# A change to a kernel

A Trainium2 kernel in Tile. Each change is traced through the code before it is run; then its result is given, and at the end why.

## The inputs

From the reference program:

~~~python
D_MODEL = 1024
BATCH = 1
SEQ = 1024
DEPTH = 2
F32 = jnp.float32
N_MIXERS = 4
GRID_W = 64
MEM_LEN = 256
NORM_EPS = 1e-6
ATT_HEADS = 16
ATT_KV_HEADS = 4
ATT_HEAD_DIM = D_MODEL // ATT_HEADS
ATT_Q_W = ATT_HEADS * ATT_HEAD_DIM
ATT_KV_W = ATT_KV_HEADS * ATT_HEAD_DIM
ROPE_THETA = 10000.0
WINDOW = 128
ATT_BLOCK = 128
NA_ROWS_MAX = 8
NA_COLS = 16
NA_QCOLS = 16
NA_KCOLS = NA_QCOLS + NA_COLS
X_HEADS = 4
X_HEAD_DIM = 128
X_W = X_HEADS * X_HEAD_DIM
HG_KEY_DIM = 128
HG_HEADS = D_MODEL // HG_KEY_DIM
HG_VAL_DIM = D_MODEL // HG_HEADS
HG_W = HG_HEADS * HG_KEY_DIM
HG_CHUNK = 16
SSM_INNER = 2 * D_MODEL
SSM_HEAD_DIM = 64
SSM_HEADS = SSM_INNER // SSM_HEAD_DIM
SSM_GROUPS = 8
SSM_HEADS_PER_GROUP = SSM_HEADS // SSM_GROUPS
SSM_STATE = 128
SSM_CONV = 5
SSM_CHUNK = 64
SSM_CONV_DIM = SSM_INNER + 2 * SSM_GROUPS * SSM_STATE
D_FF = 2816
FFN_CONV = 3
A_IN_W = ATT_Q_W + 2 * ATT_KV_W + X_W
B_IN_W = 5 * HG_W + X_W
D_IN_W = ATT_Q_W + 2 * ATT_KV_W + X_W
~~~

The reference program's inputs, by name, type and shape:

~~~text
x: float32 [1, 1024, 1024]
mem: float32 [1, 256, 1024]
norm_g: float32 [2, 4, 1024]
mem_norm_g: float32 [1024]
w_mem_kv: float32 [2, 1024, 1024]
a_w_in: float32 [1, 1024, 2048]
a_sink: float32 [1, 16]
a_w_out: float32 [1, 1536, 1024]
b_w_in: float32 [1, 1024, 5632]
b_lb_logits: float32 [2, 2, 1024]
b_norm_g: float32 [1, 1024]
b_w_out: float32 [1, 1536, 1024]
c_w_in: float32 [0, 1024, 6720]
c_conv_w: float32 [0, 5, 4096]
c_conv_b: float32 [0, 4096]
c_dt_bias: float32 [0, 2, 32]
c_a_log: float32 [0, 2, 32]
c_d: float32 [0, 32]
c_norm_g: float32 [0, 2048]
c_w_out: float32 [0, 2560, 1024]
d_w_in: float32 [0, 1024, 2048]
d_rpb: float32 [0, 16, 15, 31]
d_w_out: float32 [0, 1536, 1024]
ffn_w_in: float32 [2, 1024, 5632]
ffn_conv_w: float32 [2, 3, 2816]
ffn_conv_b: float32 [2, 2816]
ffn_w_out: float32 [2, 2816, 1024]
~~~

## The kernel

This version passes the check below. Parts that the changes do not touch are left out, as marked.

~~~python
import numpy as np
import concourse.bass as bass
import concourse.tile as tile
from concourse import mybir
F32 = mybir.dt.float32
F32R = mybir.dt.float32r
BF16 = mybir.dt.bfloat16
U8 = mybir.dt.uint8
AF = mybir.ActivationFunctionType
ALU = mybir.AluOpType
AX = mybir.AxisListType
PSUM = bass.MemoryType.PSUM
DRAM = bass.MemoryType.DRAM
P = 128
T = 1024
D = 1024
NT = T // P
KT = D // P
NF = 22
EPS = 1e-6
XSCALE = float(np.float32(128.0 ** -0.5))
NEG = -1e30
RING = 5
STAGE = 2
def build(tc, A, out, stop_after=None, dbg=None):
    nc = tc.nc
    act, dve, pool, pe = nc.scalar, nc.vector, nc.gpsimd, nc.tensor
    bc = lambda ap, shape: ap.to_broadcast(shape)
    dram = tc.alloc_tile_pool(name="dram", bufs=1, space=DRAM)
    oT = [dram.tile([12, P, T], F32, name=f"oT{l}") for l in range(2)]
    h1d = [dram.tile([T, D], F32, name=f"h1d{l}") for l in range(2)]
    h2d = dram.tile([T, D], F32, name="h2d")
    cp = tc.alloc_tile_pool(name="const", bufs=1)
    stg = tc.alloc_tile_pool(name="stage", bufs=STAGE)
    ring = tc.alloc_tile_pool(name="ring", bufs=RING)
    up = tc.alloc_tile_pool(name="uT", bufs=1)
    ident = cp.tile([P, P], F32, name="ident")
    nc.sync.dma_start(ident, A["ident"])
    nhalf = cp.tile([P, 8], F32, name="nhalf")
    pool.memset(nhalf, -0.5)
    uh = up.tile([P, KT, T], F32R, name="uh")
    ul = up.tile([P, KT, T], F32R, name="ul")
    def wunit(src, n=1024):
        st = stg.tile([P, 1024], F32, tag="st", name="st")
        h = ring.tile([P, 1024], F32R, tag="wh", name="wh")
        l = ring.tile([P, 1024], F32R, tag="wl", name="wl")
        nc.sync.dma_start(st[:, :n], src)
        act.copy(h[:, :n], st[:, :n])
        dve.tensor_tensor(l[:, :n], st[:, :n], h[:, :n].bitcast(F32), op=ALU.subtract)
        return h, l
    def mm3(o, ah, al, bh, bl, first, last):
        pe.matmul(o, ah, bh, start=first, stop=False)
        pe.matmul(o, ah, bl, start=False, stop=False)
        pe.matmul(o, al, bh, start=False, stop=last)
    def split(h, l, src):
        act.copy(h, src)
        dve.tensor_tensor(l, src, h.bitcast(F32), op=ALU.subtract)
    def rstd_of(pl, ss, n, count, tag):
        ms = pl.tile([P, n], F32, tag=tag + "ms", name=tag + "ms")
        dve.tensor_scalar(ms, ss, 1.0 / count, EPS, op0=ALU.mult, op1=ALU.add)
        rs = pl.tile([P, n], F32, tag=tag + "rs", name=tag + "rs")
        pool.tensor_tensor(rs, ms, nhalf[:, :n], op=ALU.pow)
        return rs
    def sumsq(pl, src, ss, tag="junk"):
        j = pl.tile([P, 1024], BF16, tag=tag, bufs=1, name=tag)
        n = src.shape[-1]
        act.activation(j[:, :n], src, AF.Square, accum_out=ss)
    def grow(pl, src_row, name):
        g = pl.tile([P, D], F32, tag=name, bufs=1, name=name)
        nc.sync.dma_start(g, src_row.to_broadcast([P, D]))
        return g
    def norm_T(pl, pst, src, g, dh, dl, t, tag="n"):
        ss = pl.tile([P, 1], F32, tag=tag + "ss", name=tag + "ss")
        sumsq(pl, src, ss)
        rs = rstd_of(pl, ss, 1, D, tag)
        u = pl.tile([P, D], F32, tag=tag + "u", name=tag + "u")
        dve.scalar_tensor_tensor(u, src, rs[:, 0:1], g, op0=ALU.mult, op1=ALU.mult)
        for b in range(2):
            ps = pst.tile([P, 4, P], F32, tag="pt", name="pt")
            for k in range(4):
                pe.transpose(ps[:, k, :], u[:, (4 * b + k) * P:(4 * b + k + 1) * P], ident)
            split(dh[:, 4 * b:4 * b + 4, t * P:(t + 1) * P],
                  dl[:, 4 * b:4 * b + 4, t * P:(t + 1) * P], ps)
    def memory_kv(l, kp, tp, pst, psb):
        mh = tp.tile([P, KT, 256], F32R, bufs=1, name="mh")
        ml = tp.tile([P, KT, 256], F32R, bufs=1, name="ml")
        g = grow(tp, A["mem_norm_g"], "gm")
        for t in range(2):
            mt = tp.tile([P, D], F32, tag="x", bufs=3, name="memt")
            nc.sync.dma_start(mt, A["mem"][t * P:(t + 1) * P, :])
            norm_T(tp, pst, mt, g, mh, ml, t)
        kmh = kp.tile([P, 4, 256], F32R, name="kmh")
        kml = kp.tile([P, 4, 256], F32R, name="kml")
        vmh = kp.tile([P, 2, 512], F32R, name="vmh")
        vml = kp.tile([P, 2, 512], F32R, name="vml")
        for h in range(4):
            wh, wl = wunit(A["wmk"][l, h])
            ps = psb.tile([P, 512], F32, tag="pb", name="pb")
            for k in range(KT):
                c = slice(k * P, (k + 1) * P)
                mm3(ps[:, :256], wh[:, c], wl[:, c], mh[:, k, :], ml[:, k, :], k == 0, k == KT - 1)
            split(kmh[:, h, :], kml[:, h, :], ps[:, :256])
        pv = [psb.tile([P, 512], F32, tag="pb", name="pb") for _ in range(2)]
        for u in range(4):
            wh, wl = wunit(A["wmv"][l, u])
            for i in range(2):
                k = 2 * u + i
                c = slice(i * 512, (i + 1) * 512)
                for t in range(2):
                    m = slice(t * P, (t + 1) * P)
                    mm3(pv[t], mh[:, k, m], ml[:, k, m], wh[:, c], wl[:, c], k == 0, k == KT - 1)
        for t in range(2):
            split(vmh[:, t, :], vml[:, t, :], pv[t])
        return kmh, kml, vmh, vml
    def cross(l, kv, wp, pst, psb):
        kmh, kml, vmh, vml = kv
        for h in range(4):
            wh, wl = wunit(A["wxq"][l, h])
            for b in range(2):
                ps = psb.tile([P, 512], F32, tag="pb", name="pb")
                for k in range(KT):
                    c = slice(k * P, (k + 1) * P)
                    m = slice(b * 512, (b + 1) * 512)
                    mm3(ps, wh[:, c], wl[:, c], uh[:, k, m], ul[:, k, m], k == 0, k == KT - 1)
                xh = wp.tile([P, 512], F32R, tag="xh", name="xh")
                xl = wp.tile([P, 512], F32R, tag="xl", name="xl")
                split(xh, xl, ps)
                pt = [wp.tile([P, 4, 256], F32, tag="xp", name="xp")]
                sums = wp.tile([P, 4], F32, tag="xsum", name="xsum")
                nm = wp.tile([P, 4], F32, tag="xnm", name="xnm")
                rd = wp.tile([P, 4], F32, tag="xrd", name="xrd")
                for i in range(2):
                    s = psb.tile([P, 2, 256], F32, tag="pb", name="pb")
                    for j in range(2):
                        m = slice((2 * i + j) * P, (2 * i + j + 1) * P)
                        mm3(s[:, j, :], xh[:, m], xl[:, m], kmh[:, h, :], kml[:, h, :], True, True)
                    e = slice(2 * i, 2 * i + 2)
                    dve.reduce_max(nm[:, e], s, axis=AX.X)
                    dve.tensor_scalar_mul(nm[:, e], nm[:, e], -XSCALE)
                    for j in range(2):
                        q = 2 * i + j
                        act.activation(pt[0][:, q, :], s[:, j, :], AF.Exp, bias=nm[:, q:q + 1],
                                       scale=XSCALE, accum_out=sums[:, q:q + 1])
                dve.reciprocal(rd, sums)
                for q in range(4):
                    pool.tensor_scalar_mul(pt[0][:, q, :], pt[0][:, q, :], rd[:, q:q + 1])
                po = psb.tile([P, 512], F32, tag="pb", name="pb")
                for m in range(2):
                    tp = pst.tile([P, 4, P], F32, tag="pt", name="pt")
                    for q in range(4):
                        pe.transpose(tp[:, q, :], pt[0][:, q, m * P:(m + 1) * P], ident)
                    ph = wp.tile([P, 512], F32R, tag="xph", name="xph")
                    pl = wp.tile([P, 512], F32R, tag="xpl", name="xpl")
                    split(ph, pl, tp.rearrange("p a b -> p (a b)"))
                    hd = slice(h * P, (h + 1) * P)
                    mm3(po, vmh[:, m, hd], vml[:, m, hd], ph, pl, m == 0, m == 1)
                ot = wp.tile([P, 512], F32, tag="xo", name="xo")
                act.copy(ot, po)
                nc.sync.dma_start(oT[l][8 + h, :, b * 512:(b + 1) * 512], ot)
    def window():
        ap_ = tc.alloc_tile_pool(name="attn", bufs=2, reuse_waits="tile")
        psp = tc.alloc_tile_pool(name="aps", bufs=1, space=PSUM, reuse_waits="tile")
        cos = ap_.tile([P, NT, 32], F32, bufs=1, name="cos")
        sin = ap_.tile([P, NT, 2, 32], F32, bufs=1, name="sin")
        wmask = ap_.tile([P, 384], F32, bufs=1, name="wmask")
        sk = ap_.tile([P, 16], F32, bufs=1, name="sk")
        sk8 = ap_.tile([P, 16], F32, bufs=1, name="sk8")
        nc.sync.dma_start(cos, A["cos"])
        nc.sync.dma_start(sin, A["sin"])
        nc.sync.dma_start(wmask, A["wmask"])
        nc.sync.dma_start(sk, A["a_sink"].to_broadcast([P, 16]))
        dve.tensor_scalar_mul(sk8, sk, 8.0)
        c4 = lambda ap: ap.rearrange("p (h a c) -> p h a c", a=2, c=32)
        def proj(g):
            us = [wunit(A["wqkv"][g, u], 768) for u in range(4)]
            qs = [ap_.tile([P, T], F32R, tag="qs", bufs=6, name="qs") for _ in range(4)]
            kh = ap_.tile([P, T], F32R, tag="kh", name="kh")
            kl = ap_.tile([P, T], F32R, tag="kl", name="kl")
            v = ap_.tile([P, NT, P], F32R, tag="v", name="v")
            for b in range(2):
                tps = None
                rqs = []
                for tt in range(4):
                    t = 4 * b + tt
                    ps = psp.tile([P, 384], F32, tag="pj", bufs=2, name="pj")
                    for k in range(KT):
                        wh, wl = us[k // 2]
                        c = slice((k % 2) * 384, (k % 2 + 1) * 384)
                        m = slice(t * P, (t + 1) * P)
                        mm3(ps, uh[:, k, m], ul[:, k, m], wh[:, c], wl[:, c], k == 0, k == KT - 1)
                    t1 = ap_.tile([P, 320], F32, tag="t1", name="t1")
                    t2 = ap_.tile([P, 320], F32, tag="t2", name="t2")
                    rq = ap_.tile([P, 384], F32, tag="rq", bufs=5, name="rq")
                    cb = bc(cos[:, t, :].unsqueeze(1).unsqueeze(1), [P, 5, 2, 32])
                    sb = bc(sin[:, t, :, :].unsqueeze(1), [P, 5, 2, 32])
                    dve.tensor_tensor(c4(t1), c4(ps[:, :320]), cb, op=ALU.mult)
                    dve.tensor_tensor(c4(t2), c4(ps[:, :320])[:, :, ::-1, :], sb, op=ALU.mult)
                    pool.tensor_tensor(rq[:, :320], t1, t2, op=ALU.add)
                    pool.tensor_tensor(rq[:, 320:], t1[:, 256:], t2[:, 256:], op=ALU.add)
                    act.copy(v[:, t, :64], ps[:, 320:])
                    dve.tensor_tensor(v[:, t, 64:], ps[:, 320:], v[:, t, :64].bitcast(F32), op=ALU.subtract)
                    rqs.append(rq)
                hs = slice(b * 512, (b + 1) * 512)
                for w in range(3):
                    tp = psp.tile([P, 4, P], F32, tag="pt", bufs=2, name="pt")
                    for tt in range(4):
                        pe.transpose(tp[:, tt, :], rqs[tt][:, w * P:(w + 1) * P], ident)
                    tp = tp.rearrange("p a b -> p (a b)")
                    if w == 2:
                        split(kh[:, hs], kl[:, hs], tp)
                    else:
                        lo, hi = slice(0, 64), slice(64, 128)
                        q0, q1 = qs[2 * w], qs[2 * w + 1]
                        act.copy(q0[lo, hs], tp[lo])
                        dve.tensor_tensor(q0[hi, hs], tp[lo], q0[lo, hs].bitcast(F32), op=ALU.subtract)
                        act.copy(q1[hi, hs], tp[hi])
                        dve.tensor_tensor(q1[lo, hs], tp[hi], q1[hi, hs].bitcast(F32), op=ALU.subtract)
            return qs, kh, kl, v
        def attend(g, qkv):
            qs, kh, kl, v = qkv
            for b in range(2):
                o = ap_.tile([64, 4, 512], F32, tag="o", bufs=1, name="o")
                for nn in range(4):
                    n = 4 * b + nn
                    lo, hi = max(n - 1, 0), min(n + 2, NT)
                    w = (hi - lo) * P
                    mo = (lo - (n - 1)) * P
                    sm = ap_.tile([P, 4, 384], F32, tag="sm", name="sm")
                    st = {x: ap_.tile([P, 4], F32, tag=x, name=x) for x in ("mx", "nm", "es", "su", "rd")}
                    for j in range(4):
                        s = psp.tile([P, 384], F32, tag="ps", bufs=2, name="ps")
                        m = slice(n * P, (n + 1) * P)
                        pe.matmul(s[:, :w], qs[j][:, m], kh[:, lo * P:hi * P], start=True, stop=False)
                        pe.matmul(s[:, :w], qs[j][:, m], kl[:, lo * P:hi * P], start=False, stop=True)
                        hd = 4 * g + j
                        dve.tensor_tensor_reduce(out=sm[:, j, :w], in0=s[:, :w], in1=wmask[:, mo:mo + w],
                                                 scale=1.0, scalar=sk8[:, hd:hd + 1], op0=ALU.add, op1=ALU.max,
                                                 accum_out=st["mx"][:, j:j + 1])
                    dve.tensor_scalar_mul(st["nm"], st["mx"], -0.125)
                    dve.tensor_tensor(st["es"], sk[:, 4 * g:4 * g + 4], st["nm"], op=ALU.add)
                    act.activation(st["es"], st["es"], AF.Exp)
                    for j in range(4):
                        act.activation(sm[:, j, :w], sm[:, j, :w], AF.Exp, bias=st["nm"][:, j:j + 1], scale=0.125,
                                       accum_out=st["su"][:, j:j + 1])
                    dve.tensor_tensor(st["su"], st["su"], st["es"], op=ALU.add)
                    dve.reciprocal(st["rd"], st["su"])
                    for j in range(4):
                        pool.tensor_scalar_mul(sm[:, j, :w], sm[:, j, :w], st["rd"][:, j:j + 1])
                    po = psp.tile([P, 4, P], F32, tag="po", bufs=2, name="po")
                    for c in range(hi - lo):
                        tp = psp.tile([P, 4, P], F32, tag="pt", bufs=2, name="pt")
                        for j in range(4):
                            pe.transpose(tp[:, j, :], sm[:, j, c * P:(c + 1) * P], ident)
                        ph = ap_.tile([P, 4, P], F32R, tag="ph", bufs=2, name="ph")
                        pl = ap_.tile([P, 4, P], F32R, tag="pl", bufs=2, name="pl")
                        split(ph, pl, tp)
                        pe.matmul(po, v[:, lo + c, :], ph, start=c == 0, stop=False)
                        pe.matmul(po, v[:, lo + c, :], pl, start=False, stop=c == hi - lo - 1)
                    ov = o[:, :, nn * P:(nn + 1) * P]
                    act.copy(ov, po[64:])
                    dve.tensor_tensor(ov, po[:64], ov, op=ALU.add)
                for hp in range(2):
                    nc.sync.dma_start(
                        oT[0][2 * g:2 * g + 2, hp * 64:(hp + 1) * 64, b * 512:(b + 1) * 512].rearrange("a d t -> d a t"),
                        o[:, hp::2, :])
        cur = proj(0)
        for g in range(4):
            attend(g, cur)
            if g < 3:
                cur = proj(g + 1)
        psp.release()
        ap_.release()
    def w_out(l, src, key):
        wp = tc.alloc_tile_pool(name=f"wo{l}", bufs=2, reuse_waits="tile")
        psp = tc.alloc_tile_pool(name=f"wops{l}", bufs=2, space=PSUM, reuse_waits="tile")
        g1 = grow(wp, A["norm_g"][l, 1:2, :], "g1")
        g2 = grow(wp, A["norm_g"][l, 2:3, :], "g2")
        y0 = wp.tile([P, NT, 512], F32, bufs=1, name="y0")
        for b in range(2):
            us = [wunit(A[key][b, u]) for u in range(6)] if RING >= 6 else None
            if us is None:
                us = []
                for u in range(6):
                    if u < RING:
                        us.append(wunit(A[key][b, u]))
                    else:
                        h = wp.tile([P, 1024], F32R, tag="xwh", bufs=1, name="xwh")
                        lo_ = wp.tile([P, 1024], F32R, tag="xwl", bufs=1, name="xwl")
                        st = stg.tile([P, 1024], F32, tag="st", name="st")
                        nc.sync.dma_start(st, A[key][b, u])
                        split(h, lo_, st)
                        us.append((h, lo_))
            for t in range(NT):
                ts_ = slice(t * P, (t + 1) * P)
                o = wp.tile([P, 12, P], F32, tag="o", bufs=1, name="o")
                nc.sync.dma_start(o, oT[l][:, :, ts_].rearrange("k p t -> p k t"))
                oh = wp.tile([P, 12, P], F32R, tag="oh", bufs=2, name="oh")
                ol = wp.tile([P, 12, P], F32R, tag="ol", bufs=2, name="ol")
                split(oh, ol, o)
                ps = psp.tile([P, 512], F32, tag="pb", bufs=4, name="pb")
                for k in range(12):
                    wh, wl = us[k // 2]
                    c = slice((k % 2) * 512, (k % 2 + 1) * 512)
                    mm3(ps, oh[:, k, :], ol[:, k, :], wh[:, c], wl[:, c], k == 0, k == 11)
                if b == 0:
                    act.copy(y0[:, t, :], ps)
                    continue
                x = wp.tile([P, D], F32, tag="x", bufs=1, name="x")
                nc.sync.dma_start(x, src[ts_, :])
                s2 = wp.tile([P, 2], F32, tag="s2", name="s2")
                sumsq(wp, y0[:, t, :], s2[:, 0:1])
                sumsq(wp, ps, s2[:, 1:2])
                ss = wp.tile([P, 1], F32, tag="ss1", name="ss1")
                dve.tensor_tensor(ss, s2[:, 0:1], s2[:, 1:2], op=ALU.add)
                rs = rstd_of(wp, ss, 1, D, "p")
                h1 = wp.tile([P, D], F32, tag="h1", bufs=2, name="h1")
# ... lines 317 to 323 left out
    def ffn(l, dst, gnext):
        fp = tc.alloc_tile_pool(name=f"ff{l}", bufs=2, reuse_waits="tile")
        psp = tc.alloc_tile_pool(name=f"ffps{l}", bufs=2, space=PSUM, reuse_waits="tile")
        cw = fp.tile([P, NF, 3], F32, bufs=1, name="cw")
        cb = fp.tile([P, NF], F32, bufs=1, name="cb")
        nc.sync.dma_start(cw, A["conv_w"][l])
        nc.sync.dma_start(cb, A["conv_b"][l])
        y = fp.tile([P, NT, D], F32, bufs=1, name="y")
        def first(f):
            wg, wu = wunit(A["ffw1"][l, 2 * f]), wunit(A["ffw1"][l, 2 * f + 1])
            pg = psp.tile([P, T], F32, tag="pgu", bufs=2, name="pg")
            pu = psp.tile([P, T], F32, tag="pgu", bufs=2, name="pu")
# ... lines 336 to 342 left out
            c = fp.tile([P, T], F32, tag="c", name="c")
# ... lines 344 to 348 left out
            hh = fp.tile([P, T], F32R, tag="hh", name="hh")
            hl = fp.tile([P, T], F32R, tag="hl", name="hl")
            split(hh, hl, c)
            return hh, hl
        def second(f, hid):
            hh, hl = hid
            wh, wl = wunit(A["ffw2"][l, f])
            for t in range(NT):
                m = slice(t * P, (t + 1) * P)
                for b in range(2):
                    c = slice(b * 512, (b + 1) * 512)
                    ps = psp.tile([P, 512], F32, tag="py", bufs=4, name="py")
# ... lines 361 to 371 left out
        np_ = tc.alloc_tile_pool(name=f"fn{l}", bufs=2, reuse_waits="tile")
        g3 = grow(np_, A["norm_g"][l, 3:4, :], "g3")
        g0 = grow(np_, A["norm_g"][l + 1, 0:1, :], "g0") if gnext else None
        for t in range(NT):
            ts_ = slice(t * P, (t + 1) * P)
            x = np_.tile([P, D], F32, tag="x", bufs=1, name="x")
            nc.sync.dma_start(x, h1d[l][ts_, :])
            ss = np_.tile([P, 1], F32, tag="ss1", name="ss1")
            sumsq(np_, y[:, t, :], ss)
# ... lines 381 to 383 left out
            dve.tensor_tensor(yt, yt, x, op=ALU.add)
            nc.sync.dma_start(dst[ts_, :], yt)
            if gnext:
                pst = PT(psp)
                norm_T(np_, pst, yt, g0, uh, ul, t)
        np_.release()
        psp.release()
        fp.release()
    class PT:
        def __init__(self, pl):
            self.pl = pl
        def tile(self, shape, dt, tag, name):
            return self.pl.tile(shape, dt, tag="py", bufs=4, name=name)
    def hgrn():
        l = 1
        wp = tc.alloc_tile_pool(name="hg", bufs=2, reuse_waits="tile")
        psp = tc.alloc_tile_pool(name="hgps", bufs=1, space=PSUM, reuse_waits="tile")
        one = lambda shape, name, dt=F32: wp.tile(shape, dt, bufs=1, name=name)
        lg = one([P, 2, 2, 8], "lg")
        nc.sync.dma_start(lg, A["lb_logits"])
        bng = one([P, 8], "bng")
        nc.sync.dma_start(bng, A["b_norm_g"])
        gm = [one([P, 512], f"gm{d}", U8) for d in range(2)]
        for d in range(2):
            gf = wp.tile([P, 512], F32, tag="E", bufs=4, name="gf")
            nc.sync.dma_start(gf, A["gmask"][d])
            dve.tensor_copy(gm[d], gf)
        smask = one([P, 512], "smask")
# ... lines 412 to 428 left out
        def proj(h):
            r = {"q": [], "s": [[], []]}
            us = [wunit(A["wvg"][h, u]) for u in range(2)]
            v = wp.tile([P, NT, P], F32, tag="v", name="v")
            gs = wp.tile([P, NT, P], F32, tag="gs", name="gs")
            for t2 in range(4):
                ps = psp.tile([P, 2, 2, P], F32, tag="pj", bufs=3, name="pj")
                for i in range(2):
                    m = slice((2 * t2 + i) * P, (2 * t2 + i + 1) * P)
                    for k in range(KT):
                        wh, wl = us[k // 4]
                        c = slice((k % 4) * 256, (k % 4 + 1) * 256)
                        mm3(ps[:, i, :, :].rearrange("p a b -> p (a b)"), uh[:, k, m], ul[:, k, m],
                            wh[:, c], wl[:, c], k == 0, k == KT - 1)
                e = slice(2 * t2, 2 * t2 + 2)
                act.activation(gs[:, e, :], ps[:, :, 1, :], AF.Sigmoid)
                dve.tensor_tensor(gs[:, e, :], ps[:, :, 1, :], gs[:, e, :], op=ALU.mult)
                dve.tensor_copy(v[:, e, :], ps[:, :, 0, :])
            r["v"], r["gs"] = v, gs
            us = [wunit(A["wqz"][h, u]) for u in range(3)]
            for b in range(2):
                for w in range(3):
                    ps = psp.tile([P, 512], F32, tag="pj", bufs=3, name="pj")
                    wh, wl = us[w]
                    m = slice(b * 512, (b + 1) * 512)
                    for k in range(KT):
                        c = slice(k * P, (k + 1) * P)
                        mm3(ps, wh[:, c], wl[:, c], uh[:, k, m], ul[:, k, m], k == 0, k == KT - 1)
                    if w == 0:
                        q = wp.tile([P, 512], F32, tag="q", bufs=3, name="q")
                        act.activation(q, ps, AF.Sigmoid)
                        dve.tensor_tensor(q, ps, q, op=ALU.mult)
                        r["q"].append(q)
                    else:
                        s = wp.tile([P, 512], F32, tag=f"s{w}", bufs=3, name="s")
                        act.activation(s, ps, AF.Sigmoid)
                        r["s"][w - 1].append(s)
            return r
        def direction(h, r, d, b, qin, S, first):
# ... lines 468 to 471 left out
            R = wp.tile([P, 512], F32, tag="R", bufs=2, name="R")
            B = wp.tile([P, 512], F32, tag="B", bufs=2, name="B")
            act.activation(R, k, AF.Ln)
            pool.tensor_scalar(k, k, -1.0, 1.0, op0=ALU.mult, op1=ALU.add)
            dve.tensor_tensor_scan(B[:, rev], smask, R[:, rev], 0.0, op0=ALU.mult, op1=ALU.add)
            def halves(x, n):
                x = x.rearrange("p (b a c) -> p b a c", a=2, c=n)
                return x[:, :, lt, :], x[:, :, er, :]
            def E():
                return wp.tile([P, 512], F32, tag="E", bufs=4, name="E")
# ... lines 482 to 484 left out
            pa = psp.tile([P, 4, P], F32, tag="pa", bufs=2, name="pa")
# ... lines 486 to 496 left out
            for c in range(4):
                cs = slice(c * P, (c + 1) * P)
                pe.matmul(pa[:, c, :], E2[:, cs], E1[:, cs], start=True, stop=True)
            def step(n):
                Bl, Be = halves(B, n)
                Rl, Re = halves(R, n)
                e = 0 if d else n - 1
                nb = 512 // (2 * n)
                dve.tensor_tensor(Re, Re, bc(Bl[:, :, e:e + 1], [P, nb, n]), op=ALU.add)
                dve.tensor_tensor(Bl, Bl, bc(Be[:, :, e:e + 1], [P, nb, n]), op=ALU.add)
            for n in (32, 64):
                step(n // 2)
                G = E()
# ... lines 510 to 526 left out
            EB, ER = E(), E()
            act.activation(EB, B, AF.Exp)
            act.activation(ER, R, AF.Exp)
            dec = wp.tile([P, 4], F32, tag="dec", bufs=2, name="dec")
# ... lines 531 to 537 left out
            tp = psp.tile([P, 4, P], F32, tag="pt", bufs=1, name="pt")
            for c in range(4):
                pe.transpose(tp[:, c, :], ER[:, c * P:(c + 1) * P], ident)
            kT = wp.tile([P, 4, P], F32, tag="kT", bufs=2, name="kT")
            act.copy(kT, tp)
            pu = psp.tile([P, 4, P], F32, tag="pu", bufs=1, name="pu")
# ... lines 544 to 555 left out
        def head(h, r):
            qin = [wp.tile([P, T], F32, tag=f"qin{d}", bufs=1, name="qin") for d in range(2)]
            S = [wp.tile([P, NT, P], F32, tag=f"S{d}", bufs=1, name="S") for d in range(2)]
            for d, b in ((0, 0), (1, 1), (0, 1), (1, 0)):
                direction(h, r, d, b, qin[d], S[d], False)
            for b in (1, 0):
                bs = slice(4 * b, 4 * b + 4)
                As = wp.tile([P, 4, P], F32, tag="As", bufs=2, name="As")
                pool.tensor_tensor(As, Am[0][:, bs, :], Am[1][:, bs, :], op=ALU.add)
                po = psp.tile([P, 4, P], F32, tag="po", bufs=1, name="po")
                ss = wp.tile([P, 4], F32, tag="oss", name="oss")
# ... lines 567 to 579 left out
                on = wp.tile([P, 4, P], F32, tag="on", bufs=1, name="on")
# ... lines 581 to 583 left out
                tp = psp.tile([P, 4, P], F32, tag="pt", bufs=1, name="pt")
                for c in range(4):
                    pe.transpose(tp[:, c, :], on[:, c, :], ident)
                ot = wp.tile([P, 4, P], F32, tag="ot", bufs=2, name="ot")
                act.activation(ot, tp, AF.Identity, scale=bng[:, h:h + 1])
                nc.sync.dma_start(oT[1][h, :, b * 512:(b + 1) * 512], ot.rearrange("p c t -> p (c t)"))
        cur = proj(0)
        for h in range(8):
            head(h, cur)
            if h < 7:
                cur = proj(h + 1)
        psp.release()
        wp.release()
    def mem_phase(l, norm_first):
        kp = tc.alloc_tile_pool(name=f"kv{l}", bufs=1, reuse_waits="tile")
        psp = tc.alloc_tile_pool(name=f"mps{l}", bufs=2, space=PSUM, reuse_waits="tile")
        psb = tc.alloc_tile_pool(name=f"mpb{l}", bufs=6, space=PSUM, reuse_waits="tile")
        tp = tc.alloc_tile_pool(name=f"mt{l}", bufs=2, reuse_waits="tile")
        if norm_first:
            g = grow(tp, A["norm_g"][0, 0:1, :], "g0")
            for t in range(NT):
                x = tp.tile([P, D], F32, tag="x", bufs=3, name="x")
                nc.sync.dma_start(x, A["x"][t * P:(t + 1) * P, :])
                norm_T(tp, psp, x, g, uh, ul, t)
        kv = memory_kv(l, kp, tp, psp, psb)
        tp.release()
        wp = tc.alloc_tile_pool(name=f"cx{l}", bufs=2, reuse_waits="tile")
        cross(l, kv, wp, psp, psb)
        wp.release()
        psb.release()
        psp.release()
        kp.release()
    phases = [
        ("mem0", lambda: mem_phase(0, True)),
        ("win", window),
        ("wo0", lambda: w_out(0, A["x"], "wout0")),
        ("ffn0", lambda: ffn(0, h2d, True)),
        ("mem1", lambda: mem_phase(1, False)),
        ("hgrn", hgrn),
        ("wo1", lambda: w_out(1, h2d, "wout1")),
        ("ffn1", lambda: ffn(1, out, False)),
    ]
    for name, f in phases:
# ... lines 627 to 633 left out
def prepare(i):
    c = np.ascontiguousarray
    f = {k: np.asarray(v) for k, v in i.items()}
    L = 2
    def units(w, cols):
        n = w.shape[1] // cols
        return c(w.reshape(8, P, n, cols).transpose(2, 1, 0, 3))
# ... lines 641 to 678 left out
    inv = (np.float32(10000.0) ** (-np.arange(32, dtype=np.float32) / np.float32(32))).astype(np.float32)
    ang = (np.arange(T, dtype=np.float32)[:, None] * inv[None, :]).astype(np.float32)
    co, si = np.cos(ang).astype(np.float32), np.sin(ang).astype(np.float32)
    a["cos"] = c(co.reshape(NT, P, 32).transpose(1, 0, 2))
    a["sin"] = c(np.stack([-si, si], 1).reshape(NT, P, 2, 32).transpose(1, 0, 2, 3))
    q, j = np.arange(P)[:, None], np.arange(384)[None, :]
    a["wmask"] = np.where((j >= q) & (j <= q + 256), 0.0, NEG).astype(np.float32)
    s, t = np.arange(P)[:, None], np.arange(P)[None, :]
    a["gmask"] = np.stack([np.tile((s <= t).astype(np.float32), (1, 4)), np.tile((s >= t).astype(np.float32), (1, 4))])
    return {k: c(v) for k, v in a.items()}
def kernel(**inputs):
    import concourse.bacc as _bacc
    from concourse.bass_utils import run_bass_kernel_spmd as _run
    arrays = prepare(inputs)
    nc = _bacc.Bacc("TRN2", target_bir_lowering=False, num_devices=1)
    aps = {k: nc.dram_tensor(f"in_{k}_dram", v.shape, mybir.dt.from_np(v.dtype), kind="ExternalInput").ap()
           for k, v in arrays.items()}
    out = nc.dram_tensor("out_0_dram", (T, D), F32, kind="ExternalOutput").ap()
    with tile.TileContext(nc) as tc:
        build(tc, aps, out)
    r = _run(nc, [{f"in_{k}_dram": v for k, v in arrays.items()}], core_ids=[0])
    return r.results[0]["out_0_dram"].reshape(1, T, D)
~~~

## The check

Each version is built for the chip and then run in the instruction-level simulator with its race detector on. The run must end, and the outputs must be finite and agree with the reference within bounds. A version can fail by a data race, a semaphore race, a deadlock, NaN or inf, wrong values, a read of memory that it has not written, or a refusal by the build. The simulator fills memory that was never written with NaN and refuses most reads of bytes that still belong to an earlier tile. Tile gives a tile its slot at its first write; tiles of one tag take their slots in the order in which the code first writes them, while other ready work may be reordered; a deadlock over slots is found when the kernel is built.

## Change 1, to the kernel above

~~~diff
--- before.py
+++ after.py
@@ -22,6 +22,7 @@
 NEG = -1e30
 RING = 5
 STAGE = 2
+QS = 10
 def build(tc, A, out, stop_after=None, dbg=None):
     nc = tc.nc
     act, dve, pool, pe = nc.scalar, nc.vector, nc.gpsimd, nc.tensor
@@ -81,6 +82,7 @@
                 pe.transpose(ps[:, k, :], u[:, (4 * b + k) * P:(4 * b + k + 1) * P], ident)
             split(dh[:, 4 * b:4 * b + 4, t * P:(t + 1) * P],
                   dl[:, 4 * b:4 * b + 4, t * P:(t + 1) * P], ps)
+    kvd = [dram.tile([4, P, 2, 256], F32, name=f"kvd{l}") for l in range(2)]
     def memory_kv(l, kp, tp, pst, psb):
         mh = tp.tile([P, KT, 256], F32R, bufs=1, name="mh")
         ml = tp.tile([P, KT, 256], F32R, bufs=1, name="ml")
@@ -89,17 +91,15 @@
             mt = tp.tile([P, D], F32, tag="x", bufs=3, name="memt")
             nc.sync.dma_start(mt, A["mem"][t * P:(t + 1) * P, :])
             norm_T(tp, pst, mt, g, mh, ml, t)
-        kmh = kp.tile([P, 4, 256], F32R, name="kmh")
-        kml = kp.tile([P, 4, 256], F32R, name="kml")
-        vmh = kp.tile([P, 2, 512], F32R, name="vmh")
-        vml = kp.tile([P, 2, 512], F32R, name="vml")
+        km = kp.tile([P, 4, 256], F32, name="km")
+        vm = kp.tile([P, 2, 512], F32, name="vm")
         for h in range(4):
             wh, wl = wunit(A["wmk"][l, h])
             ps = psb.tile([P, 512], F32, tag="pb", name="pb")
             for k in range(KT):
                 c = slice(k * P, (k + 1) * P)
                 mm3(ps[:, :256], wh[:, c], wl[:, c], mh[:, k, :], ml[:, k, :], k == 0, k == KT - 1)
-            split(kmh[:, h, :], kml[:, h, :], ps[:, :256])
+            act.copy(km[:, h, :], ps[:, :256])
         pv = [psb.tile([P, 512], F32, tag="pb", name="pb") for _ in range(2)]
         for u in range(4):
             wh, wl = wunit(A["wmv"][l, u])
@@ -110,53 +110,59 @@
                     m = slice(t * P, (t + 1) * P)
                     mm3(pv[t], mh[:, k, m], ml[:, k, m], wh[:, c], wl[:, c], k == 0, k == KT - 1)
         for t in range(2):
-            split(vmh[:, t, :], vml[:, t, :], pv[t])
-        return kmh, kml, vmh, vml
-    def cross(l, kv, wp, pst, psb):
-        kmh, kml, vmh, vml = kv
-        for h in range(4):
-            wh, wl = wunit(A["wxq"][l, h])
-            for b in range(2):
-                ps = psb.tile([P, 512], F32, tag="pb", name="pb")
-                for k in range(KT):
-                    c = slice(k * P, (k + 1) * P)
-                    m = slice(b * 512, (b + 1) * 512)
-                    mm3(ps, wh[:, c], wl[:, c], uh[:, k, m], ul[:, k, m], k == 0, k == KT - 1)
-                xh = wp.tile([P, 512], F32R, tag="xh", name="xh")
-                xl = wp.tile([P, 512], F32R, tag="xl", name="xl")
-                split(xh, xl, ps)
-                pt = [wp.tile([P, 4, 256], F32, tag="xp", name="xp")]
-                sums = wp.tile([P, 4], F32, tag="xsum", name="xsum")
-                nm = wp.tile([P, 4], F32, tag="xnm", name="xnm")
-                rd = wp.tile([P, 4], F32, tag="xrd", name="xrd")
-                for i in range(2):
-                    s = psb.tile([P, 2, 256], F32, tag="pb", name="pb")
-                    for j in range(2):
-                        m = slice((2 * i + j) * P, (2 * i + j + 1) * P)
-                        mm3(s[:, j, :], xh[:, m], xl[:, m], kmh[:, h, :], kml[:, h, :], True, True)
-                    e = slice(2 * i, 2 * i + 2)
-                    dve.reduce_max(nm[:, e], s, axis=AX.X)
-                    dve.tensor_scalar_mul(nm[:, e], nm[:, e], -XSCALE)
-                    for j in range(2):
-                        q = 2 * i + j
-                        act.activation(pt[0][:, q, :], s[:, j, :], AF.Exp, bias=nm[:, q:q + 1],
-                                       scale=XSCALE, accum_out=sums[:, q:q + 1])
-                dve.reciprocal(rd, sums)
-                for q in range(4):
-                    pool.tensor_scalar_mul(pt[0][:, q, :], pt[0][:, q, :], rd[:, q:q + 1])
-                po = psb.tile([P, 512], F32, tag="pb", name="pb")
-                for m in range(2):
-                    tp = pst.tile([P, 4, P], F32, tag="pt", name="pt")
-                    for q in range(4):
-                        pe.transpose(tp[:, q, :], pt[0][:, q, m * P:(m + 1) * P], ident)
-                    ph = wp.tile([P, 512], F32R, tag="xph", name="xph")
-                    pl = wp.tile([P, 512], F32R, tag="xpl", name="xpl")
-                    split(ph, pl, tp.rearrange("p a b -> p (a b)"))
-                    hd = slice(h * P, (h + 1) * P)
-                    mm3(po, vmh[:, m, hd], vml[:, m, hd], ph, pl, m == 0, m == 1)
-                ot = wp.tile([P, 512], F32, tag="xo", name="xo")
-                act.copy(ot, po)
-                nc.sync.dma_start(oT[l][8 + h, :, b * 512:(b + 1) * 512], ot)
+            act.copy(vm[:, t, :], pv[t])
+        nc.sync.dma_start(kvd[l][:, :, 0, :].rearrange("h p m -> p h m"), km)
+        for t in range(2):
+            nc.sync.dma_start(kvd[l][:, :, 1, t * P:(t + 1) * P].rearrange("h p d -> p h d"),
+                              vm[:, t, :].rearrange("p (h d) -> p h d", h=4))
+    def cross_head(l, h, wp):
+        kv = wp.tile([P, 2, 256], F32, tag="kv", bufs=1, name="kv")
+        kvh = wp.tile([P, 2, 256], F32R, tag="kvh", bufs=1, name="kvh")
+        kvl = wp.tile([P, 2, 256], F32R, tag="kvl", bufs=1, name="kvl")
+        nc.sync.dma_start(kv, kvd[l][h])
+        split(kvh, kvl, kv)
+        return *wunit(A["wxq"][l, h]), kvh, kvl
+    def cross_unit(l, h, b, head, wp, psp, tags):
+        wh, wl, kvh, kvl = head
+        ps = psp.tile([P, 512], F32, tag=tags["pj"][0], bufs=tags["pj"][1], name="pj")
+        for k in range(KT):
+            c = slice(k * P, (k + 1) * P)
+            m = slice(b * 512, (b + 1) * 512)
+            mm3(ps, wh[:, c], wl[:, c], uh[:, k, m], ul[:, k, m], k == 0, k == KT - 1)
+        xh = wp.tile([P, 512], F32R, tag="xh", bufs=1, name="xh")
+        xl = wp.tile([P, 512], F32R, tag="xl", bufs=1, name="xl")
+        split(xh, xl, ps)
+        p = wp.tile([P, 4, 256], F32, tag="sm", name="xp")
+        st = {x: wp.tile([P, 4], F32, tag=x, name=x) for x in ("nm", "su", "rd")}
+        for i in range(2):
+            s = psp.tile([P, 2, 256], F32, tag=tags["ps"][0], bufs=tags["ps"][1], name="ps")
+            for j in range(2):
+                m = slice((2 * i + j) * P, (2 * i + j + 1) * P)
+                mm3(s[:, j, :], xh[:, m], xl[:, m], kvh[:, 0, :], kvl[:, 0, :], True, True)
+            e = slice(2 * i, 2 * i + 2)
+            dve.reduce_max(st["nm"][:, e], s, axis=AX.X)
+            dve.tensor_scalar_mul(st["nm"][:, e], st["nm"][:, e], -XSCALE)
+            for j in range(2):
+                q = 2 * i + j
+                act.activation(p[:, q, :], s[:, j, :], AF.Exp, bias=st["nm"][:, q:q + 1],
+                               scale=XSCALE, accum_out=st["su"][:, q:q + 1])
+        dve.reciprocal(st["rd"], st["su"])
+        for q in range(4):
+            dve.tensor_scalar_mul(p[:, q, :], p[:, q, :], st["rd"][:, q:q + 1])
+        po = psp.tile([P, 512], F32, tag=tags["po"][0], bufs=tags["po"][1], name="po")
+        for m in range(2):
+            tp = psp.tile([P, 4, P], F32, tag=tags["pt"][0], bufs=tags["pt"][1], name="pt")
+            for q in range(4):
+                pe.transpose(tp[:, q, :], p[:, q, m * P:(m + 1) * P], ident)
+            ph = wp.tile([P, 4, P], F32R, tag="ph", name="ph")
+            pl = wp.tile([P, 4, P], F32R, tag="pl", name="pl")
+            split(ph, pl, tp)
+            f2 = lambda x: x.rearrange("p a b -> p (a b)")
+            hd = slice(m * P, (m + 1) * P)
+            mm3(po, kvh[:, 1, hd], kvl[:, 1, hd], f2(ph), f2(pl), m == 0, m == 1)
+        ot = wp.tile([P, 512], F32, tag="xo", bufs=1, name="xo")
+        act.copy(ot, po)
+        nc.sync.dma_start(oT[l][8 + h, :, b * 512:(b + 1) * 512], ot)
     def window():
         ap_ = tc.alloc_tile_pool(name="attn", bufs=2, reuse_waits="tile")
         psp = tc.alloc_tile_pool(name="aps", bufs=1, space=PSUM, reuse_waits="tile")
@@ -171,9 +177,13 @@
         nc.sync.dma_start(sk, A["a_sink"].to_broadcast([P, 16]))
         dve.tensor_scalar_mul(sk8, sk, 8.0)
         c4 = lambda ap: ap.rearrange("p (h a c) -> p h a c", a=2, c=32)
+        tags = {"pj": ("pj", 2), "ps": ("ps", 2), "pt": ("pt", 2), "po": ("po", 1)}
+        xhead = [None]
+        units = [(h, b) for h in range(4) for b in range(2)]
+        XU = [(0, 1), (0, 1), (1, 1), (2, 2)]
         def proj(g):
             us = [wunit(A["wqkv"][g, u], 768) for u in range(4)]
-            qs = [ap_.tile([P, T], F32R, tag="qs", bufs=6, name="qs") for _ in range(4)]
+            qs = [[None] * 2 for _ in range(4)]
             kh = ap_.tile([P, T], F32R, tag="kh", name="kh")
             kl = ap_.tile([P, T], F32R, tag="kl", name="kl")
             v = ap_.tile([P, NT, P], F32R, tag="v", name="v")
@@ -202,7 +212,7 @@
                     rqs.append(rq)
                 hs = slice(b * 512, (b + 1) * 512)
                 for w in range(3):
-                    tp = psp.tile([P, 4, P], F32, tag="pt", bufs=2, name="pt")
+                    tp = psp.tile([P, 4, P], F32, tag="ptq", bufs=1, name="ptq")
                     for tt in range(4):
                         pe.transpose(tp[:, tt, :], rqs[tt][:, w * P:(w + 1) * P], ident)
                     tp = tp.rearrange("p a b -> p (a b)")
@@ -210,17 +220,19 @@
                         split(kh[:, hs], kl[:, hs], tp)
                     else:
                         lo, hi = slice(0, 64), slice(64, 128)
-                        q0, q1 = qs[2 * w], qs[2 * w + 1]
-                        act.copy(q0[lo, hs], tp[lo])
-                        dve.tensor_tensor(q0[hi, hs], tp[lo], q0[lo, hs].bitcast(F32), op=ALU.subtract)
-                        act.copy(q1[hi, hs], tp[hi])
-                        dve.tensor_tensor(q1[lo, hs], tp[hi], q1[hi, hs].bitcast(F32), op=ALU.subtract)
+                        q0, q1 = [ap_.tile([P, 512], F32R, tag="qs", bufs=QS, name="qs") for _ in range(2)]
+                        qs[2 * w][b], qs[2 * w + 1][b] = q0, q1
+                        act.copy(q0[lo], tp[lo])
+                        dve.tensor_tensor(q0[hi], tp[lo], q0[lo].bitcast(F32), op=ALU.subtract)
+                        act.copy(q1[hi], tp[hi])
+                        dve.tensor_tensor(q1[lo], tp[hi], q1[hi].bitcast(F32), op=ALU.subtract)
             return qs, kh, kl, v
         def attend(g, qkv):
             qs, kh, kl, v = qkv
             for b in range(2):
-                o = ap_.tile([64, 4, 512], F32, tag="o", bufs=1, name="o")
                 for nn in range(4):
+                    if nn % 2 == 0:
+                        o = ap_.tile([64, 4, 256], F32, tag="o", bufs=2, name="o")
                     n = 4 * b + nn
                     lo, hi = max(n - 1, 0), min(n + 2, NT)
                     w = (hi - lo) * P
@@ -229,9 +241,9 @@
                     st = {x: ap_.tile([P, 4], F32, tag=x, name=x) for x in ("mx", "nm", "es", "su", "rd")}
                     for j in range(4):
                         s = psp.tile([P, 384], F32, tag="ps", bufs=2, name="ps")
-                        m = slice(n * P, (n + 1) * P)
-                        pe.matmul(s[:, :w], qs[j][:, m], kh[:, lo * P:hi * P], start=True, stop=False)
-                        pe.matmul(s[:, :w], qs[j][:, m], kl[:, lo * P:hi * P], start=False, stop=True)
+                        m = slice(nn * P, (nn + 1) * P)
+                        pe.matmul(s[:, :w], qs[j][b][:, m], kh[:, lo * P:hi * P], start=True, stop=False)
+                        pe.matmul(s[:, :w], qs[j][b][:, m], kl[:, lo * P:hi * P], start=False, stop=True)
                         hd = 4 * g + j
                         dve.tensor_tensor_reduce(out=sm[:, j, :w], in0=s[:, :w], in1=wmask[:, mo:mo + w],
                                                  scale=1.0, scalar=sk8[:, hd:hd + 1], op0=ALU.add, op1=ALU.max,
@@ -245,8 +257,8 @@
                     dve.tensor_tensor(st["su"], st["su"], st["es"], op=ALU.add)
                     dve.reciprocal(st["rd"], st["su"])
                     for j in range(4):
-                        pool.tensor_scalar_mul(sm[:, j, :w], sm[:, j, :w], st["rd"][:, j:j + 1])
-                    po = psp.tile([P, 4, P], F32, tag="po", bufs=2, name="po")
+                        dve.tensor_scalar_mul(sm[:, j, :w], sm[:, j, :w], st["rd"][:, j:j + 1])
+                    po = psp.tile([P, 4, P], F32, tag="po", bufs=1, name="po")
                     for c in range(hi - lo):
                         tp = psp.tile([P, 4, P], F32, tag="pt", bufs=2, name="pt")
                         for j in range(4):
@@ -256,13 +268,20 @@
                         split(ph, pl, tp)
                         pe.matmul(po, v[:, lo + c, :], ph, start=c == 0, stop=False)
                         pe.matmul(po, v[:, lo + c, :], pl, start=False, stop=c == hi - lo - 1)
-                    ov = o[:, :, nn * P:(nn + 1) * P]
+                    ov = o[:, :, (nn % 2) * P:(nn % 2 + 1) * P]
                     act.copy(ov, po[64:])
                     dve.tensor_tensor(ov, po[:64], ov, op=ALU.add)
-                for hp in range(2):
-                    nc.sync.dma_start(
-                        oT[0][2 * g:2 * g + 2, hp * 64:(hp + 1) * 64, b * 512:(b + 1) * 512].rearrange("a d t -> d a t"),
-                        o[:, hp::2, :])
+                    if nn % 2 == 1:
+                        ts_ = slice((n - 1) * P, (n + 1) * P)
+                        for hp in range(2):
+                            nc.sync.dma_start(
+                                oT[0][2 * g:2 * g + 2, hp * 64:(hp + 1) * 64, ts_].rearrange("a d t -> d a t"),
+                                o[:, hp::2, :])
+                for _ in range(XU[g][b]):
+                    xh_, xb_ = units.pop(0)
+                    if xb_ == 0:
+                        xhead[0] = cross_head(0, xh_, ap_)
+                    cross_unit(0, xh_, xb_, xhead[0], ap_, psp, tags)
         cur = proj(0)
         for g in range(4):
             attend(g, cur)
@@ -389,6 +408,11 @@
         np_.release()
         psp.release()
         fp.release()
+    class Both:
+        def __init__(self, a, b):
+            self.a, self.b = a, b
+        def tile(self, shape, dt, tag, bufs, name):
+            return (self.a if tag == "pt" else self.b).tile(shape, dt, tag=tag, bufs=bufs, name=name)
     class PT:
         def __init__(self, pl):
             self.pl = pl
@@ -597,7 +621,7 @@
     def mem_phase(l, norm_first):
         kp = tc.alloc_tile_pool(name=f"kv{l}", bufs=1, reuse_waits="tile")
         psp = tc.alloc_tile_pool(name=f"mps{l}", bufs=2, space=PSUM, reuse_waits="tile")
-        psb = tc.alloc_tile_pool(name=f"mpb{l}", bufs=6, space=PSUM, reuse_waits="tile")
+        psb = tc.alloc_tile_pool(name=f"mpb{l}", bufs=2, space=PSUM, reuse_waits="tile")
         tp = tc.alloc_tile_pool(name=f"mt{l}", bufs=2, reuse_waits="tile")
         if norm_first:
             g = grow(tp, A["norm_g"][0, 0:1, :], "g0")
@@ -605,11 +629,16 @@
                 x = tp.tile([P, D], F32, tag="x", bufs=3, name="x")
                 nc.sync.dma_start(x, A["x"][t * P:(t + 1) * P, :])
                 norm_T(tp, psp, x, g, uh, ul, t)
-        kv = memory_kv(l, kp, tp, psp, psb)
+        memory_kv(l, kp, tp, psp, psb)
         tp.release()
-        wp = tc.alloc_tile_pool(name=f"cx{l}", bufs=2, reuse_waits="tile")
-        cross(l, kv, wp, psp, psb)
-        wp.release()
+        if l:
+            wp = tc.alloc_tile_pool(name=f"cx{l}", bufs=2, reuse_waits="tile")
+            tags = {"pj": ("pb", 2), "ps": ("psc", 2), "pt": ("pt", 2), "po": ("po", 2)}
+            for h in range(4):
+                hd = cross_head(l, h, wp)
+                for b in range(2):
+                    cross_unit(l, h, b, hd, wp, Both(psp, psb), tags)
+            wp.release()
         psb.release()
         psp.release()
         kp.release()
@@ -694,7 +723,7 @@
     aps = {k: nc.dram_tensor(f"in_{k}_dram", v.shape, mybir.dt.from_np(v.dtype), kind="ExternalInput").ap()
            for k, v in arrays.items()}
     out = nc.dram_tensor("out_0_dram", (T, D), F32, kind="ExternalOutput").ap()
-    with tile.TileContext(nc) as tc:
+    with tile.TileContext(nc, schedule_with_timeline_sim=True) as tc:
         build(tc, aps, out)
     r = _run(nc, [{f"in_{k}_dram": v for k, v in arrays.items()}], core_ids=[0])
     return r.results[0]["out_0_dram"].reshape(1, T, D)
~~~

### Trace

1. The diff, in order.
   - Adds `QS = 10`.
   - Adds DRAM tiles `kvd0`, `kvd1`, `[4, P, 2, 256]` F32.
   - `memory_kv` writes plain `km`, `vm`, then stores them to `kvd`.
   - `cross` becomes `cross_head` (`kv`, `kvh`, `kvl`, one ring unit) and `cross_unit` (`xh`, `xl`, `sm`, `nm`, `su`, `rd`, `ph`, `pl`, `xo`, four PSUM tags).
   - `window` gains `tags`, `units`, `XU`; `qs` becomes half tiles; transposes in `proj` move to `ptq`; `o` becomes `[64, 4, 256]` with two slots; normalisation moves to `dve`; `po` drops to one slot.
   - `Both` routes PSUM tags for layer 1.
   - `mem_phase` cuts `psb` to 2 buffers and runs cross only if `l`.
   - `TileContext` takes `schedule_with_timeline_sim=True`.

2. DRAM layout of `kvd`. The K store puts `km[p, h, m]` at `kvd[h, p, 0, m]`; both sides are `[128, 4, 256]`. The V store puts `vm[p, t, h*128+d]` at `kvd[h, p, 1, t*128+d]`; both sides are `[128, 4, 128]`. For h=3, t=1 it fills columns 128..255 of row 1. `kvh[:, 1, hd]` with `hd = m*P` therefore equals the old `vmh[:, m, h*P:(h+1)*P]`, and `kvh[:, 0, :]` equals `kmh[:, h, :]`. The three stores cover every byte of each head before `nc.sync.dma_start(kv, kvd[l][h])`. The Trainium skill's DMA page says a queue alone does not order such a load behind its store; `kvd` is a tile, so the access history supplies the semaphore wait. Layout and order hold.

3. Do the PSUM banks fit? In `window`: `pj` 2, `ps` 2, `pt` 2, `ptq` 1, `po` 1, total 8. The cross tile `[P, 2, 256]` under `ps` is 2048 bytes, one bank, and `[P, 512]` under `pj` likewise. In `mem_phase`: `pt` 2, `pb` 2, and for l=1 `psc` 2 and `po` 2, total 8. In `memory_kv`, `pv` holds both `pb` slots; the earlier `ps` tiles are evacuated by `act.copy(km...)` first and none is requested while `pv` accumulates. It fits exactly.

4. Could the weight ring deadlock, with RING = 5? `proj(0)` holds 4 units and finishes. After attend(0), b=1, `XU[0] = (0, 1)` runs unit (0,0) and takes a fifth unit for head 0, still needed by (0,1). `proj(1)` adds 4: total 5. Unit (0,1) runs at attend(1), b=1, and frees it before `proj(2)`. Units (1,0), (1,1) run in attend(2); attend(3) runs (2,0), (2,1), (3,0), (3,1). The counts sum to 8, so `units.pop(0)` never hits an empty list. Head 0 stays valid across `proj(1)` because `kvh` is next written at head 1, after (0,1). No cycle.

5. `qs` slots: `proj` writes 8 halves in the order b=0: j=0..3, b=1: j=0..3. With 10 slots, `proj(1)` starts two at once; the third waits for attend(0), b=0, which depends on nothing in `proj(1)`. In attend, n = 4b+nn and the column is `nn*P` in a 512-wide half; at n=7, columns 384..511 of `qs[j][1]`. In bounds.

6. Output pieces: n=1 stores tokens 0..255, n=7 stores 768..1023; `o[:, hp::2, :]` is `[64, 2, 256]` on both sides. `o` is fully written by two `ov` slices before each store. Each of the eight cross units writes its own half of `oT[0][8+h]`, so `w_out` finds all 12 blocks.

7. Are the moved operands legal? `dve.tensor_scalar_mul` on `sm` and `p` is SBUF in place with a `[P, 1]` scalar and identical input and output patterns, so the overlap warning about shifted operands does not apply. Pool never touches PSUM. `s[:, j, :]` groups start and finish one after the other in a bank; clearing written-bits of a finished group loses no data. `po` accumulates from m=0 to m=1 alone in its bank.

8. Does `window` still fit in SBUF? The change adds tiles there, so bytes per partition are added up. Persistent pools: `ident` 512, `nhalf` 32, `st` 2×4096 = 8192, `wh` and `wl` 2×5×4096 = 40960, `uh` and `ul` 2×32768 = 65536. Sum 115232.

9. `attn` before the change: `cos` 1024, `sin` 2048, `wmask` 1536, `sk` and `sk8` 128, `qs` 6×4096 = 24576, `kh` and `kl` 16384, `v` 8192, `t1` and `t2` 5120, `rq` 7680, `o` 8192, `sm` 12288, five small statistics 5×2×16 = 160, `ph` and `pl` 8192. Sum 95520. Total 210752.

10. `attn` after: `qs` 10×2048 = 20480 (−4096); `o` 2×4096 = 8192 (unchanged); `kv`, `kvh`, `kvl` 3×2048 = 6144 new; `xh`, `xl` 4096 new; `xo` 2048 new. `p` shares `sm`, and `nm`, `su`, `rd`, `ph`, `pl` share old tags. Net +8192, sum 103712, total 218944.

11. The limit. The Trainium skill's SBUF page gives 224 KiB active minus 16 KiB of descriptor scratch, about 208 KiB, which is 212992 bytes. Before: 210752, 2240 under. After: 218944, 5952 over. Could anything be released earlier? `stg`, `ring`, `up` and `cp` serve the whole program, `kp` and `tp` are already released and not counted, and every `attn` tag lives until `ap_.release()`. Any padding of small tiles only raises the sum. If the scratch were not reserved, 229376 would hold it; that is the one escape.

12. Other phases: `mem_phase(0)` after the change holds `km` and `vm` 8192, `mh` and `ml` 16384, `gm` and `g0` 8192, `x` 12288, `junk` 2048 and `nu` 8192 beside 115232, well under. The layer 1 cross pool is small too. Parts of `direction`, `ffn`, `first`, `head`, `prepare`, `second` and `w_out` are left out; the diff does not change them. The skill does not say what `schedule_with_timeline_sim` does, so nothing rests on it.

13. Weighing: data flow, bank counts, ring and slot order close. The SBUF sum for `window` exceeds the usable size by 5952 bytes on every schedule, and it is met while building, before any simulation. The expected failure is a refusal for lack of space in pool `attn`; the doubt is whether the 16 KiB reserve applies in this build.

Verdict before the run: the build refuses it (chance of passing: 27 in 100).

### Result

The version was refused by the build.

~~~text
ValueError: Not enough space for pool "attn" with 101.4375 kb per partition, max_allocated=0 in MemoryType.SB. There was 95.3125 kb per partition left
  Pool allocated at kernel.py:167
  line 727, in kernel: build(tc, aps, out)
  line 662, in build: p_.release()
~~~

## Trying a fix

Steps 10 and 11 found it: the 101.4375 kb of pool `attn` is step 10's 103712 bytes plus 160, likely padding of ten 16-byte statistics. Against 95.3125 kb left, the repair must supply 6272 bytes, so `cross_unit` and `cross_head` should borrow idle slots.

~~~diff
--- before.py
+++ after.py
@@ -117,5 +117,5 @@
                               vm[:, t, :].rearrange("p (h d) -> p h d", h=4))
     def cross_head(l, h, wp):
-        kv = wp.tile([P, 2, 256], F32, tag="kv", bufs=1, name="kv")
+        kv = stg.tile([P, 2, 256], F32, tag="st", name="kv")
         kvh = wp.tile([P, 2, 256], F32R, tag="kvh", bufs=1, name="kvh")
         kvl = wp.tile([P, 2, 256], F32R, tag="kvl", bufs=1, name="kvl")
@@ -130,6 +130,6 @@
             m = slice(b * 512, (b + 1) * 512)
             mm3(ps, wh[:, c], wl[:, c], uh[:, k, m], ul[:, k, m], k == 0, k == KT - 1)
-        xh = wp.tile([P, 512], F32R, tag="xh", bufs=1, name="xh")
-        xl = wp.tile([P, 512], F32R, tag="xl", bufs=1, name="xl")
+        xh = wp.tile([P, 512], F32R, tag="ph", name="xh")
+        xl = wp.tile([P, 512], F32R, tag="pl", name="xl")
         split(xh, xl, ps)
         p = wp.tile([P, 4, 256], F32, tag="sm", name="xp")
@@ -161,5 +161,5 @@
             hd = slice(m * P, (m + 1) * P)
             mm3(po, kvh[:, 1, hd], kvl[:, 1, hd], f2(ph), f2(pl), m == 0, m == 1)
-        ot = wp.tile([P, 512], F32, tag="xo", bufs=1, name="xo")
+        ot = wp.tile([P, 512], F32, tag="sm", name="xo")
         act.copy(ot, po)
         nc.sync.dma_start(oT[l][8 + h, :, b * 512:(b + 1) * 512], ot)
~~~

`xh` and `xl` give back 4096 bytes, `kv` 2048 and `xo` 2048, so `attn` falls to 95680 bytes against 97600 left. The borrowed tags `ph`, `pl`, `sm` and `st` each have two slots, and every wait points to earlier code: the second `ph` waits for the score matmuls that read `xh`, and `xo` sits beside `p`. The remaining risk is a fault hidden by the refusal, in the new scheduling option or the layer 1 pools. Chance of passing: 77 in 100.

The patched version passed the check.

The run confirms that `attn` now fits and that no second fault shows in the check; the patched version was not run on a chip. The patch cures the fault and keeps the whole change. It gives up some independence: the staged `kv` shares `st` with the weights, and `xo` holds an `sm` slot until its store ends. The four tag moves were tested only together; any three of them would give back 6144 bytes, less than the 6272 needed.

## Why change 1 failed

The rule comes from the message: a pool must fit in what the live pools leave per partition, whatever the schedule. A tag costs its largest tile times its `bufs`, whether or not its tiles are in use at the same time.

Before the change, cross attention had its own pool, `cx0`, released before `attn` was allocated. `attn` then needed 95680 bytes, with 1920 to spare.

On a chip. The build refuses this version, so no program exists and nothing reaches a chip.

The trace in hindsight. The forecast was right and the cause is the one traced; steps 8 to 11 decided it.

Some figures were slightly off. Step 10 gives 103712 for the pool, 160 too few; step 9's 95520 and the totals 210752 and 218944 lack the same padding. Step 11 has "5952 over", repeated in step 13: the shortfall is 6272. Step 11 has "2240 under" for the earlier version: 1920, given the same free space and padding. The free space, 97600, is also 160 below the 97760 that steps 8 and 11 imply; the printed lines do not explain this.

The result settles the doubt in steps 11 and 13 over the 16 KiB reserve: with all 224 KiB usable, more than 95.3125 KiB would be left beside these persistent pools.

To carry over. When work is moved into a phase whose pool is nearly full, add every new tag times its `bufs` to the old sum, correct it for old tags whose largest tile or `bufs` changes, pad small tiles, and compare with what the other live pools leave. When tiles then borrow the slots of another tag, recount the tiles of that tag held together.
